# A change to a kernel

A Trainium2 kernel in raw Bass. Each change is traced through the code before it is run; then its result is given, and at the end why.

## The inputs

From the reference program:

~~~python
D_MODEL = 1024
BATCH = 1
SEQ = 256
DEPTH = 2
N_MIXERS = 3
HEAD_DIM = 64
DIFF_HEADS = D_MODEL // (2 * HEAD_DIM)
ATTN_QBLOCK = 128
DIL_HEADS = D_MODEL // HEAD_DIM
DIL_PATTERNS = ((128, 1), (512, 4), (2048, 16))
DIL_QBLOCK = 64
RWKV_HEADS = D_MODEL // HEAD_DIM
DECAY_LORA = 64
AAA_LORA = 64
GATE_LORA = 128
MEM_LEN = 256
XATT_HEADS = 4
D_FF = 2816
CONV_WIDTH = 3
ALPHA = (2 * DEPTH) ** 0.25
BETA = (8 * DEPTH) ** -0.25
LN_EPS = 1e-5
GN_EPS = 64e-5
NEG_INF = -1e30
N_A = len(range(0, DEPTH, N_MIXERS))
N_B = len(range(1, DEPTH, N_MIXERS))
N_C = len(range(2, DEPTH, N_MIXERS))
GRID_W = 64
CTX_LEN = 256
N_MIXERS_2 = 2
EPS = 1e-6
SSD_EXPAND = 2
D_INNER = SSD_EXPAND * D_MODEL
SSD_HEADDIM = 64
SSD_HEADS = D_INNER // SSD_HEADDIM
SSD_GROUPS = 8
SSD_HPG = SSD_HEADS // SSD_GROUPS
SSD_STATE = 128
SSD_CONV_K = 5
SSD_CHUNK = 64
SSD_GN = SSD_GROUPS * SSD_STATE
SSD_CONV_DIM = D_INNER + 2 * SSD_GN
SSD_PROJ_DIM = D_INNER + SSD_CONV_DIM + 2 * SSD_HEADS
def setup_inputs(seed=0):
    out = dict(first_inputs(seed))
    for name, value in second_inputs(seed + 1).items():
        if name != "x":
            out[name + "_2"] = value
    return out
def setup_inputs(seed=0):
    import zlib
    import numpy as np
    out = dict(_drawn_inputs(seed))
    spreads = {}
    factors = {'diff_lambda': 5.956, 'ssd_d_skip_2': 8.0}
    for name, (base, spread) in spreads.items():
        noise = np.random.default_rng([zlib.crc32(name.encode()), seed]).standard_normal(out[name].shape)
        drawn = base * np.exp(spread * noise) if base else spread * noise
        out[name] = jnp.asarray(drawn.astype(out[name].dtype))
    for name, factor in factors.items():
        out[name] = (out[name] * factor).astype(out[name].dtype)
    return out
~~~

## The kernel

This version passes the check below. Parts that the changes do not touch are left out, as marked.

~~~python
import math
from contextlib import ExitStack, contextmanager
import concourse.bass as bass
import numpy as np
from concourse import mybir
F32 = mybir.dt.float32
F32R = mybir.dt.float32r
I32 = mybir.dt.int32
ALU = mybir.AluOpType
ACT = mybir.ActivationFunctionType
AX = mybir.AxisListType
P = 128
D = 1024
T = 256
NT = T // P
KC = D // P
SLAB = 2048
RING = 4
# ... lines 19 to 31 left out
NEG = 1e30
DI = 2048
SH = 32
SG = 8
# ... lines 36 to 61 left out
FIRST = {}
_at = 0
for _name, _n in STAGES:
    FIRST[_name] = _at
# ... lines 66 to 69 left out
PT = {}
# ... lines 71 to 78 left out
ROW = {}
_at = 0
for _name, _n in [("lambda", 256), ("subln", 128), ("dt_bias", 64), ("a_log", 64), ("d_skip", 32)]:
    ROW[_name] = slice(_at, _at + _n)
    _at += _n
NROW = _at
LNROWS = 14
MORE_SEMS = ["in_ctx", "in_wdt", "mod_ready", "n_ready", "abs_ready", "e_ready", "dA_ready",
# ... lines 87 to 93 stand in the diff
        self.n, self.local, self.per, self.i = {}, {}, None, None
    def now(self, key):
        base = self.n.get(key, 0)
        if self.per is None:
            return base
        step = self.per.get(key, 0)
# ... lines 100 to 117 left out
    def took(self, name, k=1):
        return self.up(("took", name), k)
    def own(self, name):
        return self.up(("own", name))
    def filled(self, b):
        return self.up(("bank", b))
    def freed(self, b):
        return self.up(("freed", b))
def build(nc, slabs, x_in, xT_in, memT_in, ctx_in, pt_in, row_in, ln_in, wdt_in, out):
    with ExitStack() as ctx:
        def sb(name, shape, dt=F32):
            return ctx.enter_context(nc.sbuf_tensor(name, shape, dt))
# ... lines 130 to 133 left out
        S = {name: ctx.enter_context(nc.semaphore(name)) for name in SEMS}
        landed = [ctx.enter_context(nc.semaphore(f"slab_landed{s}")) for s in range(RING)]
        full = {r: [ctx.enter_context(nc.semaphore(f"full_{r}{b}")) for b in range(8)]
                for r in ("act", "dve")}
        free = {r: [ctx.enter_context(nc.semaphore(f"free_{r}{b}")) for b in range(8)]
                for r in ("act", "dve")}
        bank = [ctx.enter_context(nc.psum_tensor(f"bank{b}", [P, 512], F32)) for b in range(8)]
# ... lines 141 to 143 left out
        ring = sb("ring", [P, RING, SLAB])
# ... lines 145 to 147 left out
        xT = xt2[:, :, T:2 * T]
        sideT = xt2[:, :, 0:T]
        ident = sb("ident", [P, P])
        dist0 = sb("dist0", [P, 2 * T])
        dist_at = aligned()
        dist = sb("dist", [P, NT, 2 * T])
        tri_at = aligned()
        tri = sb("tri", [P, 4, NT, T])
        lnrow = sb("lnrow", [P, 2, D])
        pt = sb("pt", [P, NPT])
        row = sb("row", [P, NROW])
        small = sb("small", [P, 576])
        mod = sb("mod", [P, 2, 6, 8, 2])
        sc_in = sb("sc_in", [P, KC, 32])
        xlat = sb("xlat", [P, KC, T])
        arena_at = aligned()
        arena = sb("arena", [P, 28672])
        def cut(at, *dims):
            n = int(np.prod(dims))
            assert at + n <= 28672, (at, dims)
            v = arena[:, at:at + n]
            if len(dims) == 2:
                return v.rearrange("p (a b) -> p a b", a=dims[0])
            if len(dims) == 3:
                return v.rearrange("p (a b c) -> p a b c", a=dims[0], b=dims[1])
            return v
# ... lines 174 to 186 left out
        half16 = small[:, 136:152]
# ... lines 188 to 190 left out
        dtn = small[:, 312:568].rearrange("p (t h) -> p t h", t=4)
        epsb = small[:, 568:569]
        sub_col = small[:, 230:231]
        qscale = small[:, 184:192]
        tok_i = small[:, 192:200].bitcast(I32)
        tok_f = small[:, 200:206]
# ... lines 197 to 203 stand in the diff
        sS = xlat.rearrange("p a b -> p (a b)").rearrange("p (s c) -> p s c", s=2)
# ... lines 205 to 224 left out
        def part(name, at, *dims):
            return nc.alloc_sbuf_tensor_at(name, [P, *dims], F32R, offset=at)
        w_lo = part("w_lo", ring_at, RING, SLAB)
        w_hi = part("w_hi", arena_at + 4 * 20480, RING, SLAB)
        x_hi = part("x_hi", arena_at + 4 * 18432, KC, T)
# ... lines 230 to 233 left out
        h_lo = part("h_lo", arena_at + 4 * FC * T, FC, T)
        diff_i = cut(15360, 512).bitcast(I32)
        key_i = cut(15872, T).bitcast(I32)
# ... lines 237 to 244 stand in the diff
        cT = cut(12288, SG, T)
# ... lines 246 to 252 stand in the diff
        cact = cut(25088, 4, 512)
        xw = [cut(25088, 4, T), cut(26112, 4, T), sideT[:, 0:4, :], sideT[:, 4:8, :]]
        ring_y = [sideT[:, 0:2, :], sideT[:, 2:4, :]]
        ring_z = [sideT[:, 4:6, :], sideT[:, 6:8, :]]
# ... lines 257 to 262 left out
        yT_hi = part("yT_hi", arena_at, 16, T)
        yT_lo = part("yT_lo", arena_at + 4 * 18432, 16, T)
# ... lines 265 to 267 left out
        def half_slab(t, c):
# ... lines 269 to 287 stand in the diff
        diag = [cut(at, CONF_K, P) for at in (14336, 20480)]
# ... lines 289 to 297 left out
        def modulation(v, L, layer):
            v.wait_ge(full["dve"][4], L.filled(4))
            bias = pt[:, PT[f"ada_b{layer}"]].unsqueeze(2).to_broadcast([P, 48, 2])
            v.tensor_tensor(mod[:, layer, :, :, :].rearrange("p a c s -> p (a c) s"),
                            bank[4][:, 0:96].rearrange("p (a s) -> p a s", s=2), bias,
                            ALU.add).then_inc(free["dve"][4], 1)
            v.wait_ge(free["dve"][4], L.freed(4))
        def more_pool(pool, L, rstd, ln_rows, lo, los):
            def lo_half(c):
                pool.wait_ge(S["hi_ready"], L.took("hi_ready"))
                pool.tensor_tensor(half_slab(w_lo, c), half_slab(ring, c), half_of(c)[:, :, :].bitcast(F32),
                                   ALU.subtract).then_inc(S["lo_ready"], 1)
            def lo_swo(j):
                s = (FIRST["swo"] + j) % RING
                for h in range(2):
                    c = slice(h * SLAB // 2, (h + 1) * SLAB // 2)
                    pool.wait_ge(S["hi_ready"], L.took("hi_ready"))
                    pool.tensor_tensor(w_lo[:, s, c], ring[:, s, c], w_swo[j % 4][:, c].bitcast(F32),
                                       ALU.subtract).then_inc(S["lo_ready"], 1)
            def bias_load(k):
                pool.dma_start(lnrow[:, 1:2, :], ln_in[:, k:k + 1, :].to_broadcast([P, 1, D])
                               ).then_inc(S["in_ln"], 16)
            for c in range(4):
                lo_half(c)
            rstd()
# ... lines 323 to 330 stand in the diff
                                            (ALU.is_gt, 1), (ALU.is_gt, -1)]):
                pool.affine_select(out=tri[:, m, :, :], in_=tri[:, m, :, :], compare_op=op,
                                   fill=0.0, base=0, pattern=[[-sign * P, NT], [sign, T]],
                                   channel_multiplier=-sign).then_inc(S["consts"], 1)
# ... lines 335 to 343 stand in the diff
            lo("h0", 1)
# ... lines 345 to 371 left out
        def more_vector(v, L, step, network, split_x, by_chunks, norm_stats, norm_scale):
# ... lines 373 to 424 left out
            def rms_var(acc2, width):
                v.tensor_scalar(var2, acc2, 1.0 / width, EPS, ALU.mult, ALU.add) \
                    .then_inc(S["var_ready"], 1)
                v.wait_ge(S["var_ready"], L.own("var_ready"))
# ... lines 429 to 442 left out
            for q in range(4):
# ... lines 444 to 446 left out
                v.tensor_tensor(s_lo[:, ck, 0:T], sideT[:, ck, :], s_hi[:, 0, ck, :].bitcast(F32),
                                ALU.subtract).then_inc(S["c_split"], 1)
# ... lines 449 to 452 left out
            v.wait_ge(S["sq_ready"], L.took("sq_ready"))
# ... lines 454 to 457 left out
            v.wait_ge(S["sq_ready"], L.took("sq_ready"))
# ... lines 459 to 461 left out
            for q in range(4):
                v.wait_ge(free["act"][4 + q], marks["latT"][4 + q])
                ck = slice(2 * q, 2 * q + 2)
                step(v.tensor_copy(s_hi[:, 1, ck, :], xlat[:, ck, :]))
# ... lines 466 to 472 stand in the diff
                u, m, z, z2, s, e = tmp
                v.wait_ge(full["dve"][7], L.filled(7))
                v.tensor_tensor(u, bank[7][:, 0:256].rearrange("p (t h) -> p t h", t=4),
                                row[:, ROW["dt_bias"]].unsqueeze(1).to_broadcast([P, 4, 64]),
                                ALU.add).then_inc(free["dve"][7], 1)
                v.wait_ge(free["dve"][7], L.freed(7))
# ... lines 479 to 499 left out
            def sums_of_time():
                v.wait_ge(full["dve"][5], L.filled(5))
                v.tensor_copy(cumN, bank[5][:, 0:256]).then_inc(free["dve"][5], 1)
                v.wait_ge(free["dve"][5], L.freed(5))
                v.tensor_scalar(nac, cumN[:, 0:128].rearrange("p (t h) -> p t h", t=NT),
# ... lines 505 to 511 stand in the diff
                                     eN[:, 128:256].rearrange("p (t h) -> p t h", t=NT),
# ... lines 513 to 551 left out
            def heads4(ap):
                return ap.rearrange("p t (h e) -> p t h e", h=4)
            for g in range(4):
                states(g)
            for j in range(4):
# ... lines 557 to 562 left out
                ins.then_inc(free["dve"][j], 1)
# ... lines 564 to 598 stand in the diff
                v.wait_ge(S["y_hi"], L.took("y_hi"))
# ... lines 600 to 653 stand in the diff
            network("h0")
# ... lines 655 to 658 left out
            for j in range(KC):
                v.wait_ge(free["act"][j % 4], marks["pw1"][j % 4] + j // 4 + 1)
# ... lines 661 to 734 left out
        def more_scalar(a, L, copy_out, proj_T, proj_N, x_to_T, network, hi):
# ... lines 736 to 760 left out
            def hi_swo(j):
                g = FIRST["swo"] + j
                a.wait_ge(landed[g % RING], 16 * (g // RING + 1))
                for h in range(2):
                    c = slice(h * SLAB // 2, (h + 1) * SLAB // 2)
                    a.activation(w_swo[j % 4][:, c], ring[:, g % RING, c], ACT.Copy) \
                        .then_inc(S["hi_ready"], 1)
            def first_tap(dst, src, j):
                scw, scb = PT["scw"].start + 64 + j, PT["scb"].start + j
                return a.activation(dst, src, ACT.Identity, scale=pt[:, scw:scw + 1],
                                    bias=pt[:, scb:scb + 1])
# ... lines 772 to 774 left out
            for tt in range(NT):
                a.wait_ge(S["x_ready"], marks["x_ready"] + 2 * (tt + 1))
                a.activation(junk[tt], x[:, tt, :], ACT.Square, accum_out=sq[:, 1, tt:tt + 1]) \
                    .then_inc(S["sq_ready"], 1)
# ... lines 779 to 781 left out
            a.activation(expA, row[:, ROW["a_log"]], ACT.Exp).then_inc(S["a_step"], 1)
            for j in range(24 + 2):
                if j == 1:
                    copy_out(7, dtT[:, T:2 * T], bank[7][:, 0:T])
                if j < 24:
                    a.wait_ge(full["act"][j % 4], L.filled(j % 4))
                    first_tap(cpre[:, j % 4, :], bank[j % 4][:, :], j).then_inc(S["pre0_ready"], 1)
                    hi_half(j + 4)
                if j == 3:
                    a.wait_ge(S["abs_ready"], L.took("abs_ready"))
                    a.activation(tmp[5], tmp[4], ACT.Exp, scale=-1.0).then_inc(S["e_ready"], 1)
                if j >= 2:
# ... lines 794 to 801 stand in the diff
                if j == 7:
                    a.wait_ge(S["cum_ready"], L.took("cum_ready"))
# ... lines 804 to 817 stand in the diff
                    part = slice(c * T, (c + 1) * T)
                    first_tap(cpre[:, j, part], bank[j][:, part], 24 + 2 * j + c) \
                        .then_inc(S["pre0_ready" if c else "a_step"], 1)
# ... lines 821 to 823 left out
                a.wait_ge(free["dve"][j], marks["conv"][j] + 7)
                a.activation(cT[:, 2 * j:2 * j + 2, :], cpre[:, j, :].rearrange(
                    "p (c t) -> p c t", c=2), ACT.Silu).then_inc(
                        S["conv_done" if j == 3 else "a_step"], 1)
            for g in range(SG):
# ... lines 829 to 874 stand in the diff
            hi("h0", 1)
            def row_squares(n):
                for tt in range(NT):
                    for h in range(2):
                        c = slice(h * 512, (h + 1) * 512)
                        a.wait_ge(S["res_ready"], L.took("res_ready"))
                        a.activation(xn[n][:, tt, c], x[:, tt, c], ACT.Square, scale=1.0 / 32,
                                     accum_out=sq4[:, 2 * tt + h:2 * tt + h + 1]) \
                            .then_inc(S["sq_ready"], 1)
# ... lines 884 to 930 left out
        def more_tensor(pe, L, free_of, frees, fill, slab, begun, col_T, col_T_split, col_N, rows,
# ... lines 932 to 1024 left out
            for j in range(24 + 2):
# ... lines 1026 to 1034 left out
                if j == 2:
                    pe.wait_ge(S["dt_ready"], L.took("dt_ready"))
# ... lines 1037 to 1043 stand in the diff
                    pe.wait_ge(S["consts"], L.took("consts", 4))
                    for b_ in (5, 6):
                        pe.wait_ge(free_of(b_), frees(b_))
                    for n, (stream, masks) in enumerate([(2, (0, 1)), (0, (3, 2))]):
                        for tt in range(NT):
                            for d, mk in enumerate(masks):
                                at = n * 128 + tt * 64 + 32 * d
                                for st in range(NT):
                                    ins = pe.matmul(bank[5][:, at:at + 32],
                                                    tri[:, mk, st, tt * P:(tt + 1) * P],
# ... lines 1054 to 1062 stand in the diff
                if j >= 2:
                    k = j - 2
# ... lines 1065 to 1071 stand in the diff
            marks["xs"] = mark("act")
            for j in range(4):
# ... lines 1074 to 1078 left out
            for g in range(SG):
# ... lines 1080 to 1082 left out
                for d in range(2):
                    for st in range(NT):
                        ins = pe.matmul(bank[b][:, d * 256:(d + 1) * 256],
                                        bN[:, st, g * P:(g + 1) * P],
                                        xw[g % 4][:, 2 * d + st, :],
                                        start=(st == 0), stop=(st == NT - 1))
                fill(ins, b, "act")
            for b_ in (0, 1, 2, 3, 4, 5, 6, 7):
# ... lines 1091 to 1154 stand in the diff
                s = (FIRST["swo"] + j) % RING
                wh = w_swo[j % 4][:, :].rearrange("p (k c) -> p k c", k=2)
                wl = w_lo[:, s, :].rearrange("p (k c) -> p k c", k=2)
                t = slice(tt * P, (tt + 1) * P)
                for k in ks:
                    sh, sl = yT_hi[:, 2 * j + k, t], yT_lo[:, 2 * j + k, t]
                    first, end = j == 0 and k == 0, j == 7 and k == 1
                    for n, (st, w) in enumerate([(sh, wh), (sh, wl), (sl, wh)]):
                        for h in hs:
# ... lines 1164 to 1166 left out
                            begun(ins, begins and k == ks[0] and n == 0 and h == hs[0])
                            if end and n == 2:
# ... lines 1169 to 1182 stand in the diff
                swo_tile(7, 1, (0, 1), (h,), h == 0)
            to_T(xn[0], between=(0, 5))
            marks["xh0"] = mark("act")
# ... lines 1186 to 1226 left out
        marks = {}
# ... lines 1228 to 1238 left out
            def free_of(b):
                return free[last.get(b, "act")][b]
            def frees(b):
                return L.now((last.get(b, "act"), b))
            def fill(ins, b, first, then=None):
                ins.then_inc(full[first][b], 1)
                last[b] = then or first
                L.up((last[b], b))
# ... lines 1247 to 1250 left out
            def slab(stage, u, i=0):
                g = FIRST[stage] + u
                pe.wait_ge(landed[g % RING], 16 * (g // RING + 1) + i * 16)
                return ring[:, g % RING, :]
            def begun(ins, first, slabs=1):
                if first and slabs:
                    ins.then_inc(S["slab_begun"], slabs)
# ... lines 1258 to 1267 left out
            def col_N(stage, u, b, reader, src, i=0):
                w = slab(stage, u, i).rearrange("p (k c) -> p k c", k=KC)
                pe.wait_ge(free_of(b), frees(b))
                for tt in range(NT):
                    for k in range(KC):
                        ins = pe.matmul(bank[b][:, tt * 256:(tt + 1) * 256],
                                        src[:, k, tt * P:(tt + 1) * P], w[:, k, :],
                                        start=(k == 0), stop=(k == KC - 1))
                        begun(ins, tt == 0 and k == 0)
                fill(ins, b, reader)
# ... lines 1278 to 1779 left out
            def step(ins):
                ins.then_inc(S["v_step"], 1)
                v.wait_ge(S["v_step"], L.own("v_step"))
# ... lines 1783 to 2097 left out
            def copy_out(b, dst, src=None, **kw):
                a.wait_ge(full["act"][b], L.filled(b))
                a.activation(dst, bank[b][:, :] if src is None else src,
                             ACT.Copy if not kw else ACT.Identity, **kw).then_inc(free["act"][b], 1)
                L.freed(b)
# ... lines 2103 to 2401 left out
~~~

## The check

Each version is built for the chip and then run in the instruction-level simulator with its race detector on. The run must end, and the outputs must be finite and agree with the reference within bounds. A version can fail by a data race, a semaphore race, a deadlock, NaN or inf, wrong values, a read of memory that it has not written, or a refusal by the build. The simulator fills memory that was never written with NaN and refuses most reads of bytes that still belong to an earlier tile.

## Change 1, to the kernel above

~~~diff
--- before.py
+++ after.py
@@ -87,7 +87,8 @@
              "cum_ready", "ean_ready", "cact_ready", "conv_done", "xw_ready", "dec_ready",
              "m_ready", "m_used", "v_ready", "row_used", "out_ready", "qscale_ready",
              "sq_ready", "wdt_hi", "wdt_ready", "c_split", "pre0_ready", "dt_ready", "yz_ready",
-             "y_hi", "o_hi", "var_o", "rstd_o", "x_hi", "res_ready"]
+             "y_hi", "o_hi", "var_o", "rstd_o", "x_hi", "res_ready",
+             "ea_ready", "g_off", "h0_used", "y_split", "yy_ready", "ssq_ready"]
 class Ledger:
     def __init__(self, eng, sems):
         self.eng, self.sems = eng, sems
@@ -197,7 +198,7 @@
         sq = small[:, 206:210].rearrange("p (s t) -> p s t", s=2)
         var2 = small[:, 210:212]
         rstd2 = small[:, 212:214]
-        ssum = small[:, 214:230].rearrange("p (t g) -> p t g", t=NT)
+        dcol = small[:, 232:248]
         qT = cut(0, 8, T)
         kT = cut(2048, 8, T)
         vN = cut(4096, NT, D)
@@ -237,8 +238,8 @@
         res_i = cut(16128, T).bitcast(I32)
         far, near = cut(10240, T), cut(10496, T)
         block = ctx.enter_context(nc.Block())
-        xsN = cut(0, 4, DI)
-        xs_ctx, xs_lat = xsN[:, 0:2, :], xsN[:, 2:4, :]
+        xs_ctx = cut(0, NT, DI)
+        xsT = cut(4096, 16, T)
         bN = cut(8192, NT, D)
         xdt = cut(8192, 2, 2, 512)
         bT = cut(10240, SG, T)
@@ -246,7 +247,6 @@
         h0T = cut(14336, SG, 512)
         ctxN = cut(16384, NT, D)
         junk = [cut(at, D) for at in (10240, 11264, 12288)]
-        junk_y = cut(18432, 16, T)
         dtT = cut(22528, 512)
         xn2 = cut(23040, NT, D)
         cpre = cut(23040, 4, 512)
@@ -269,19 +269,21 @@
             s = (FIRST["sxb"] + c // 2) % RING
             return t[:, s, :].rearrange("p (k c) -> p k c", k=KC)[:, :, (c % 2) * P:(c % 2 + 1) * P]
         seg = cut(22528, 2, 768)
-        mT = cut(24064, 2, 768)
+        mT = [cut(24064, 768), cut(24832, 768), lnrow[:, 1, 0:768],
+              tri[:, 2:4, :, :].rearrange("p a b c -> p (a b c)")[:, 0:768]]
+        cea = [xT[:, 2 * i:2 * i + 2, :] for i in range(4)]
+        ea = [dist[:, i, :].rearrange("p (d t) -> p d t", d=2) for i in range(2)]
+        ssq = dist0[:, :]
         gT = cut(25600, 2, 768)
-        t1 = dist[:, 0, :]
-        t2 = dist[:, 1, :]
         dA = cut(27136, 4, 64)
         cumN = cut(27392, 256)
         eN = cut(27648, 256)
         nac = cut(27904, NT, 64)
-        acT = cut(28032, 256)
+        acT = part("acT", arena_at + 4 * 28032, T)
         expA = cut(28288, 64)
         wend = cut(28352, NT, 64)
         tmp = [cut(20480 + 256 * i, 4, 64) for i in range(6)]
-        pair_sum = cut(28480, 64)
+        pair_sum = part("pair_sum", arena_at + 4 * 28480, 64)
         sq4 = small[:, 206:210]
         uraw = cut(0, 8, 512)
         uT = cut(4096, KC, T)
@@ -323,8 +325,6 @@
             rstd()
             rstd(second=True)
             rstd(second=True)
-            pool.wait_ge(S["x_ready"], L.took("x_ready", 2 * NT))
-            bias_load(12)
             pool.memset(tri[:, :, :, :], 1.0).then_inc(S["g_step"], 1)
             pool.wait_ge(S["g_step"], L.own("g_step"))
             for m, (op, sign) in enumerate([(ALU.is_ge, 1), (ALU.is_ge, -1),
@@ -335,9 +335,26 @@
                 pool.wait_ge(S["consts"], L.own("consts"))
             for c in range(4, 32):
                 lo_half(c)
-            for j in range(6):
+            pool.memset(ssq, 0.0).then_inc(S["g_step"], 1)
+            pool.wait_ge(S["g_step"], L.own("g_step"))
+            def add_squares(g):
+                pool.wait_ge(S["yy_ready"], g + 1)
+                pool.tensor_tensor(ssq.rearrange("p (c t) -> p c t", c=2),
+                                   ssq.rearrange("p (c t) -> p c t", c=2), ring_z[g % 2], ALU.add) \
+                    .then_inc(S["ssq_ready"], 1)
+                pool.wait_ge(S["ssq_ready"], L.own("ssq_ready"))
+            for g in range(6):
+                add_squares(g)
+            lo_swo(0)
+            add_squares(6)
+            for j in range(1, 4):
                 lo_swo(j)
+            add_squares(7)
+            lo_swo(4)
+            lo_swo(5)
             rstd(second=True)
+            pool.wait_ge(S["x_ready"], L.took("x_ready", 2 * NT))
+            bias_load(12)
             lo_swo(6)
             lo_swo(7)
             lo("h0", 0)
@@ -466,7 +483,11 @@
                 v.tensor_tensor(s_lo[:, ck, T:2 * T], xlat[:, ck, :], s_hi[:, 1, ck, :].bitcast(F32),
                                 ALU.subtract).then_inc(S["x_split"], 1)
                 v.wait_ge(S["x_split"], L.own("x_split"))
-            v.tensor_tensor(pair_sum, ident[:, 0:64], ident[:, 64:128], ALU.add) \
+            skip = row[:, ROW["d_skip"]].rearrange("p (k s) -> p s k", s=2)
+            for h in range(2):
+                half_of_rows = slice(h * 64, (h + 1) * 64)
+                step(v.tensor_copy(dcol[half_of_rows, :], skip[half_of_rows, h, :]))
+            v.tensor_tensor(pair_sum[:, :], ident[:, 0:64], ident[:, 64:128], ALU.add) \
                 .then_inc(S["dt_ready"], 1)
             v.wait_ge(S["dt_ready"], L.own("dt_ready"))
             def steps_of_time():
@@ -505,7 +526,9 @@
                                 -1.0, None, ALU.mult).then_inc(S["cum_ready"], 1)
                 v.wait_ge(S["cum_ready"], L.own("cum_ready"))
                 v.wait_ge(full["dve"][6], L.filled(6))
-                v.tensor_copy(acT[0:64, :], bank[6][0:64, 0:T]).then_inc(free["dve"][6], 1)
+                step(v.tensor_copy(acT[:, :], bank[6][:, 0:T]))
+                v.tensor_tensor(acT[64:128, :], bank[6][64:128, 0:T], acT[64:128, :].bitcast(F32),
+                                ALU.subtract).then_inc(free["dve"][6], 1)
                 v.wait_ge(free["dve"][6], L.freed(6))
                 v.wait_ge(S["ean_ready"], L.took("ean_ready"))
                 step(v.tensor_tensor(wend, dtn[:, 0:2, :],
@@ -564,35 +587,57 @@
                 v.wait_ge(free["dve"][j], L.freed(j))
             for g in range(4, SG):
                 states(g)
-            step(v.tensor_scalar(tri[:, 0:2, :, :], tri[:, 0:2, :, :], 1.0, NEG, ALU.subtract,
-                                 ALU.mult))
             v.wait_ge(S["conv_done"], L.took("conv_done"))
+            def inputs_of(g):
+                v.wait_ge(full["dve"][6], L.filled(6))
+                for d in range(2):
+                    w = dtn[:, 2:4, 32 * d + 4 * g:32 * d + 4 * g + 4].unsqueeze(3) \
+                        .to_broadcast([P, NT, 4, 64])
+                    ins = v.tensor_tensor(
+                        xdt[:, g % 2, d, :].rearrange("p (t h e) -> p t h e", t=NT, h=4),
+                        bank[6][:, :].rearrange("p (t h e) -> p t h e", t=NT, h=4), w, ALU.mult)
+                    if d == 0:
+                        step(ins)
+                ins.then_inc(free["dve"][6], 1)
+                v.wait_ge(free["dve"][6], L.freed(6))
+            def masked_scores(g):
+                v.wait_ge(S["g_off"], L.took("g_off"))
+                for d in range(2):
+                    ins = v.tensor_tensor(
+                        gT[:, g % 2, 384 * d:384 * (d + 1)].rearrange("p (a b) -> p a b", a=3)[:, 0:3:2, :],
+                        bank[2][:, :].rearrange("p (a b) -> p a b", a=4)[:, 0:4:3, :],
+                        tri[:, d, 0, 0:P].unsqueeze(1).to_broadcast([P, 2, P]), ALU.mult)
+                    if d == 0:
+                        step(ins)
+                L.filled(2)
+                ins.then_inc(free["dve"][2], 1)
+                v.wait_ge(free["dve"][2], L.freed(2))
+            def head(q):
+                g = q // 4
+                if q % 4 == 0 and g:
+                    v.wait_ge(S["m_used"], g)
+                v.wait_ge(S["ea_ready"], L.took("ea_ready"))
+                step(v.tensor_tensor(cea[q % 4], ea[q % 2],
+                                     cT[:, g, :].unsqueeze(1).to_broadcast([P, 2, T]), ALU.mult))
+                v.wait_ge(free["act"][q % 2], marks["heads_act"][q % 2] + q // 2 + 1)
+                v.scalar_tensor_tensor(out=mT[q % 4], in0=seg[:, q % 2, :], scalar=1.0,
+                                       in1=gT[:, g % 2, :], op0=ALU.min, op1=ALU.mult) \
+                    .then_inc(S["m_ready"], 1)
+                v.wait_ge(S["m_ready"], L.own("m_ready"))
             def combine(g):
-                c4 = slice(g * 256, (g + 1) * 256)
-                y = ring_y[g % 2]
-                ea = eN[:, 0:128].rearrange("p (t h) -> p t h", t=NT)
-                for d, t in ((0, t1), (1, t2)):
-                    b = 5 + d
-                    v.wait_ge(full["dve"][b], L.filled(b))
-                    w = ea[:, :, 32 * d + 4 * g:32 * d + 4 * g + 4].unsqueeze(3) \
-                        .to_broadcast([P, NT, 4, 64])
-                    v.tensor_tensor(
-                t.rearrange("p (t h e) -> p t h e", t=NT, h=4),
-                bank[b][:, :].rearrange("p (t h e) -> p t h e", t=NT, h=4), w,
-                ALU.mult).then_inc(free["dve"][b], 1)
-                    v.wait_ge(free["dve"][b], L.freed(b))
-                step(v.tensor_tensor(t1, t1, t2, ALU.add))
-                v.wait_ge(full["dve"][4], L.filled(4))
-                v.tensor_tensor(y, bank[4][:, :].rearrange("p (t c) -> p t c", t=NT),
-                                t1.rearrange("p (t c) -> p t c", t=NT), ALU.add) \
-                                    .then_inc(free["dve"][4], 1)
-                v.wait_ge(free["dve"][4], L.freed(4))
-                w = row[:, ROW["d_skip"]][:, 4 * g:4 * g + 4].unsqueeze(1).unsqueeze(3) \
-                    .to_broadcast([P, NT, 4, 64])
-                step(v.tensor_tensor(t2.rearrange("p (t h e) -> p t h e", t=NT, h=4),
-                                     heads4(xs_lat[:, :, c4]), w, ALU.mult))
-                step(v.tensor_tensor(y, y, t2.rearrange("p (t c) -> p t c", t=NT), ALU.add))
-                v.wait_ge(free["act"][3], marks["heads_act"][3] + g + 1)
+                b, y = 4 + g % 2, ring_y[g % 2]
+                v.wait_ge(full["dve"][b], L.filled(b))
+                for c in range(2):
+                    ins = v.scalar_tensor_tensor(out=y[:, c, :], in0=xsT[:, 2 * g + c, :],
+                                                 scalar=dcol[:, 2 * g + c:2 * g + c + 1],
+                                                 in1=bank[b][:, c * T:(c + 1) * T],
+                                                 op0=ALU.mult, op1=ALU.add)
+                    if c == 0:
+                        step(ins)
+                ins.then_inc(free["dve"][b], 1)
+                v.wait_ge(free["dve"][b], L.freed(b))
+                zb = (3, 7)[g % 2]
+                v.wait_ge(free["act"][zb], marks["heads_act"][zb] + g // 2 + 1)
                 v.tensor_tensor(y, y, ring_z[g % 2], ALU.mult).then_inc(S["yz_ready"], 1)
                 v.wait_ge(S["yz_ready"], L.own("yz_ready"))
             def split_y(g):
@@ -600,54 +645,33 @@
                 snw = PT["snw"].start + 2 * g
                 for c in range(2):
                     ins = v.scalar_tensor_tensor(
-                        out=yT_lo[:, 2 * g + c, :], in0=bank[7][:, c * T:(c + 1) * T],
+                        out=yT_lo[:, 2 * g + c, :], in0=ring_y[g % 2][:, c, :],
                         scalar=pt[:, snw + c:snw + c + 1], in1=yT_hi[:, 2 * g + c, :].bitcast(F32),
                         op0=ALU.mult, op1=ALU.subtract)
                     if c == 0:
                         step(ins)
-                ins.then_inc(free["dve"][7], 1)
-                v.wait_ge(free["dve"][7], L.freed(7))
-            blocks = [(0, 0, 0, T, 0), (0, 1, P, T, 256), (1, 0, 0, P, 384), (1, 1, 0, T, 512)]
-            for q in range(SH + 2):
+                ins.then_inc(S["y_split"], 1)
+                v.wait_ge(S["y_split"], L.own("y_split"))
+            inputs_of(0)
+            masked_scores(0)
+            for q in range(SH + 5):
                 g, j = q // 4, q % 4
-                if q < SH:
-                    b = q % 2
-                    v.wait_ge(full["dve"][b], L.filled(b))
-                    for n, (d, st, lo, hi, at) in enumerate(blocks):
-                        ins = v.scalar_tensor_tensor(
-                            out=seg[:, q % 2, at:at + hi - lo],
-                            in0=bank[b][:, d * T + lo:d * T + hi],
-                            scalar=nac[:, st, 32 * d + q:32 * d + q + 1],
-                            in1=tri[:, d, st, lo:hi], op0=ALU.add, op1=ALU.min)
-                        if n < 3:
-                            step(ins)
-                        else:
-                            ins.then_inc(free["dve"][b], 1)
-                            v.wait_ge(free["dve"][b], L.freed(b))
-                    if j == 0:
-                        for d in range(2):
-                            w = dtn[:, 2:4, 32 * d + q:32 * d + q + 4].unsqueeze(3) \
-                                .to_broadcast([P, NT, 4, 64])
-                            step(v.tensor_tensor(
-                                xdt[:, g % 2, d, :].rearrange("p (t h e) -> p t h e", t=NT, h=4),
-                                heads4(xs_lat[:, :, g * 256:(g + 1) * 256]), w, ALU.mult))
                 if 1 <= q <= SH:
-                    k = q - 1
-                    v.wait_ge(S["dec_ready"], L.took("dec_ready"))
-                    if k == SH - 1:
-                        v.wait_ge(S["m_used"], L.took("m_used"))
-                    v.wait_ge(free["act"][2], marks["heads_act"][2] + k // 4 + 1)
-                    v.tensor_tensor(mT[:, k % 2, :], seg[:, k % 2, :],
-                                    gT[:, (k // 4) % 2, :], ALU.mult).then_inc(S["m_ready"], 1)
-                    v.wait_ge(S["m_ready"], L.own("m_ready"))
-                if q % 4 == 1 and q > 1:
-                    if g >= 2:
-                        split_y(g - 2)
-                    combine(g - 1)
-            split_y(SG - 1)
-            v.wait_ge(S["sq_ready"], L.took("sq_ready", SG))
-            step(v.tensor_reduce(var2, ssum, AX.X, ALU.add))
-            rms_var(var2, DI)
+                    head(q - 1)
+                if j == 0 and g >= 2:
+                    split_y(g - 2)
+                if j == 2:
+                    if g >= 1:
+                        combine(g - 1)
+                    if g + 1 < SG:
+                        inputs_of(g + 1)
+                if j == 3 and g + 1 < SG:
+                    masked_scores(g + 1)
+            v.wait_ge(full["dve"][6], L.filled(6))
+            v.tensor_scalar(sq[:, 0, :], bank[6][:, 0:NT], -2.0, None, ALU.mult) \
+                .then_inc(free["dve"][6], 1)
+            v.wait_ge(free["dve"][6], L.freed(6))
+            rms_var(sq[:, 0, :], DI)
             v.wait_ge(S["rstd_ready"], L.took("rstd_ready"))
             gains(0, 4, "nf0")
             residual(0, lambda tt: rms_tile(tt, xn[0]), by_row=rstd2)
@@ -794,8 +818,8 @@
                     k = j - 2
                     b = 4 + k % 4
                     if k < 16:
-                        copy_out(b, xsN[:, :, k * P:(k + 1) * P],
-                                 bank[b][:, :].rearrange("p (n c) -> p n c", n=4))
+                        copy_out(b, xs_ctx[:, :, k * P:(k + 1) * P],
+                                 bank[b][:, 0:256].rearrange("p (n c) -> p n c", n=2))
                     else:
                         copy_out(b, bN[:, :, (k - 16) * P:(k - 15) * P],
                                  bank[b][:, 0:256].rearrange("p (n c) -> p n c", n=2))
@@ -804,14 +828,10 @@
                     a.activation(eN, cumN, ACT.Exp).then_inc(S["ean_ready"], 1)
                 if j < 24:
                     a.wait_ge(free["dve"][j % 4], marks["conv"][j % 4] + j // 4 + 1)
-                    if j < 16:
-                        a.activation(cact[:, j % 4, :], cpre[:, j % 4, :], ACT.Silu) \
-                            .then_inc(S["cact_ready"], 1)
-                    else:
-                        a.activation(bT[:, j - 16, :], cpre[:, j % 4, T:2 * T], ACT.Silu) \
-                            .then_inc(S["a_step"], 1)
-                        a.activation(cact[:, j % 4, 0:T], cpre[:, j % 4, 0:T], ACT.Silu) \
-                            .then_inc(S["cact_ready"], 1)
+                    a.activation(cact[:, j % 4, 0:T], cpre[:, j % 4, 0:T], ACT.Silu) \
+                        .then_inc(S["cact_ready"], 1)
+                    a.activation(xsT[:, j, :] if j < 16 else bT[:, j - 16, :],
+                                 cpre[:, j % 4, T:2 * T], ACT.Silu).then_inc(S["a_step"], 1)
             for j in range(4):
                 a.wait_ge(full["act"][j], L.filled(j))
                 for c in range(2):
@@ -829,46 +849,60 @@
                 copy_out(4 + g % 4, h0T[:, g, :])
             def turned(g):
                 a.wait_ge(S["yz_ready"], L.took("yz_ready"))
-                for tt in range(NT):
-                    ins = a.activation(junk_y[:, 2 * g + tt, :], ring_y[g % 2][:, tt, :],
-                                       ACT.Square, accum_out=ssum[:, tt, g:g + 1])
-                    ins.then_inc(S["sq_ready" if tt else "a_step"], 1)
+                a.activation(ring_z[g % 2], ring_y[g % 2], ACT.Square).then_inc(S["yy_ready"], 1)
                 snw = PT["snw"].start + 2 * g
-                a.wait_ge(full["act"][7], L.filled(7))
                 for c in range(2):
-                    a.activation(yT_hi[:, 2 * g + c, :], bank[7][:, c * T:(c + 1) * T], ACT.Copy,
+                    a.activation(yT_hi[:, 2 * g + c, :], ring_y[g % 2][:, c, :], ACT.Copy,
                                  scale=pt[:, snw + c:snw + c + 1]) \
                         .then_inc(S["y_hi" if c else "a_step"], 1)
-            for q in range(SH):
-                g = q // 4
-                a.wait_ge(free["dve"][q % 2], marks["heads2"][q % 2] + q // 2 + 1)
-                a.activation(seg[:, q % 2, :], seg[:, q % 2, :], ACT.Exp) \
-                    .then_inc(S["dec_ready"], 1)
-                if q % 4 == 0:
-                    a.wait_ge(full["act"][2], L.filled(2))
-                    for n, (c0, c1, at) in enumerate([(0, 256, 0), (384, 512, 256), (0, 128, 384),
-                                                      (256, 512, 512)]):
-                        ins = a.activation(gT[:, g % 2, at:at + c1 - c0], bank[2][:, c0:c1],
-                                           ACT.Copy)
-                        if n == 3:
-                            ins.then_inc(free["act"][2], 1)
-                            L.freed(2)
-                        else:
-                            ins.then_inc(S["a_step"], 1)
-                if q % 4 == 1:
-                    a.wait_ge(full["act"][3], L.filled(3))
-                    a.activation(ring_z[g % 2],
-                                 bank[3][:, :].rearrange("p (t c) -> p t c", t=NT),
-                                 ACT.Silu).then_inc(free["act"][3], 1)
-                    L.freed(3)
-                if q % 4 == 3 and g >= 1:
+            def across_scores(g):
+                a.wait_ge(full["act"][2], L.filled(2))
+                a.activation(gT[:, g % 2, :].rearrange("p (a b) -> p a b", a=6)[:, 1:5:3, :],
+                             bank[2][:, P:3 * P].rearrange("p (a b) -> p a b", a=2), ACT.Copy) \
+                    .then_inc(S["g_off"], 1)
+            def gate_of(g):
+                zb = (3, 7)[g % 2]
+                a.wait_ge(full["act"][zb], L.filled(zb))
+                if g >= 2:
+                    a.wait_ge(S["ssq_ready"], g - 1)
+                a.activation(ring_z[g % 2], bank[zb][:, :].rearrange("p (c t) -> p c t", c=2),
+                             ACT.Silu).then_inc(free["act"][zb], 1)
+                L.freed(zb)
+            def decays(q):
+                b = q % 2
+                a.wait_ge(full["act"][b], L.filled(b))
+                if q >= 2:
+                    a.wait_ge(S["m_ready"], q - 1)
+                a.activation(ea[b], bank[b][:, :].rearrange("p (d t) -> p d t", d=2), ACT.Exp) \
+                    .then_inc(S["ea_ready"], 1)
+                for n, (d, st, lo, hi_, at) in enumerate([(0, 0, 0, T, 0), (0, 1, P, T, 256),
+                                                          (1, 0, 0, P, 384), (1, 1, 0, T, 512)]):
+                    ins = a.activation(seg[:, b, at:at + hi_ - lo], bank[b][:, d * T + lo:d * T + hi_],
+                                       ACT.Exp, bias=nac[:, st, 32 * d + q:32 * d + q + 1])
+                    if n == 3:
+                        ins.then_inc(free["act"][b], 1)
+                        L.freed(b)
+                    else:
+                        ins.then_inc(S["a_step"], 1)
+            across_scores(0)
+            for q in range(SH + 4):
+                g, j = q // 4, q % 4
+                if q < SH:
+                    decays(q)
+                if j == 3 and g + 1 < SG:
+                    across_scores(g + 1)
+                if j == 0 and g >= 1:
+                    gate_of(g - 1)
+                if j == 3 and g >= 1:
                     turned(g - 1)
-                if q == SH - 2:
+                if q == SH - 4:
                     hi_swo(0)
-            a.wait_ge(free["dve"][6], marks["inter"])
-            for j in range(1, 4):
-                hi_swo(j)
-            turned(SG - 1)
+                if q == SH:
+                    a.wait_ge(S["m_ready"], SH)
+                    hi_swo(1)
+                    a.wait_ge(S["h0_used"], 1)
+                    hi_swo(2)
+                    hi_swo(3)
             for j in range(4, 8):
                 hi_swo(j)
             hi("h0", 0)
@@ -1037,7 +1071,7 @@
                     pe.wait_ge(free_of(7), frees(7))
                     for t in range(4):
                         ins = pe.matmul(bank[7][:, t * 64:(t + 1) * 64], dtT[:, t * P:(t + 1) * P],
-                                        pair_sum, start=True, stop=True)
+                                        pair_sum[:, :].bitcast(F32), start=True, stop=True)
                     fill(ins, 7, "dve")
                 if j == 6:
                     pe.wait_ge(S["dA_ready"], L.took("dA_ready"))
@@ -1054,9 +1088,10 @@
                                                     dA[:, stream + st, 32 * d:32 * d + 32],
                                                     start=(st == 0), stop=(st == NT - 1))
                     fill(ins, 5, "dve")
-                    for d in range(2):
+                    for r in range(4):
+                        d = r % 2
                         for st in range(NT):
-                            ins = pe.matmul(bank[6][32 * d:32 * d + 32, 0:T],
+                            ins = pe.matmul(bank[6][32 * r:32 * r + 32, 0:T],
                                             dA[:, 2 + st, 32 * d:32 * d + 32], tri[:, d, st, :],
                                             start=(st == 0), stop=(st == NT - 1))
                     fill(ins, 6, "dve")
@@ -1065,7 +1100,7 @@
                     b = 4 + k % 4
                     pe.wait_ge(S["cact_ready"], L.took("cact_ready"))
                     pe.wait_ge(free_of(b), frees(b))
-                    for n in range(4 if k < 16 else 2):
+                    for n in range(2):
                         ins = pe.transpose(bank[b][:, n * P:(n + 1) * P],
                                            cact[:, k % 4, n * P:(n + 1) * P], ident[:, :])
                     fill(ins, b, "act")
@@ -1091,64 +1126,77 @@
                 pe.wait_ge(free_of(b_), frees(b_))
             pe.wait_ge(S["conv_done"], L.took("conv_done"))
             marks["heads2"], marks["heads_act"] = mark("dve"), mark("act")
-            def turn_y(g):
-                pe.wait_ge(S["yz_ready"], L.took("yz_ready"))
-                pe.wait_ge(free_of(7), frees(7))
-                for c in range(2):
-                    for tt in range(NT):
-                        ins = pe.transpose(bank[7][:, c * T + tt * P:c * T + (tt + 1) * P],
-                                           ring_y[g % 2][:, tt, c * P:(c + 1) * P], ident[:, :])
-                fill(ins, 7, "act", "dve")
-            for q in range(SH + 2):
+            def sums(q):
+                b = q % 2
+                pe.wait_ge(free_of(b), frees(b))
+                for d in range(2):
+                    r = 32 * d + q
+                    ins = pe.matmul(bank[b][:, d * T:(d + 1) * T],
+                                    pair_sum[:, r:r + 1].to_broadcast([P, P]), acT[:, :],
+                                    start=True, stop=True)
+                fill(ins, b, "act")
+            def gate_part(g, j):
+                zb, ch = (3, 7)[g % 2], j // 2
+                w = ring[:, (FIRST["sz"] + g) % RING, :].rearrange("p (k c) -> p k c", k=KC)
+                if j == 0:
+                    slab("sz", g)
+                    pe.wait_ge(free_of(zb), frees(zb))
+                for k in range(4 * (j % 2), 4 * (j % 2) + 4):
+                    ins = pe.matmul(bank[zb][:, ch * T:(ch + 1) * T], w[:, k, ch * P:(ch + 1) * P],
+                                    xlat[:, k, :], start=(k == 0), stop=(k == KC - 1))
+                    begun(ins, j == 0 and k == 0)
+                if j == 3:
+                    fill(ins, zb, "act")
+            def tokens_of(g):
+                pe.wait_ge(free_of(6), frees(6))
+                for tt in range(NT):
+                    for c in range(2):
+                        ins = pe.transpose(bank[6][:, tt * T + c * P:tt * T + (c + 1) * P],
+                                           xsT[:, 2 * g + c, tt * P:(tt + 1) * P], ident[:, :])
+                fill(ins, 6, "dve")
+            def scores_of(g):
+                pe.wait_ge(free_of(2), frees(2))
+                for st in range(NT):
+                    ins = pe.matmul(bank[2][:, st * T:(st + 1) * T],
+                                    bT[:, g, st * P:(st + 1) * P], cT[:, g, :],
+                                    start=True, stop=True)
+                fill(ins, 2, "act", "dve")
+            def two_heads(r):
+                g, c = r // 2, r % 2
+                b = 4 + g % 2
+                if c == 0:
+                    pe.wait_ge(free_of(b), frees(b))
+                pe.wait_ge(S["m_ready"], L.took("m_ready", 2))
+                for n, (d, st, lo, hi_, at) in enumerate([(0, None, 0, T, 0), (1, None, 0, T, 0),
+                                                          (0, 0, 0, T, 0), (1, 1, 0, T, 512),
+                                                          (0, 1, P, T, 256), (1, 0, 0, P, 384)]):
+                    for p in range(2):
+                        h = 2 * c + p
+                        e = h * 64 + (d if st is None else st) * 256
+                        ins = pe.matmul(bank[b][p * 64:(p + 1) * 64, c * T + lo:c * T + hi_],
+                                        h0T[:, g, e:e + 64] if st is None else
+                                        xdt[:, g % 2, d, e:e + 64],
+                                        cea[h][:, d, :] if st is None else
+                                        mT[h][:, at:at + hi_ - lo],
+                                        start=(n == 0), stop=(n == 5))
+                    if n == 1 and r == SH // 2 - 1:
+                        ins.then_inc(S["h0_used"], 1)
+                if c == 0:
+                    ins.then_inc(S["m_used"], 1)
+                else:
+                    fill(ins, b, "dve")
+            tokens_of(0)
+            scores_of(0)
+            for q in range(SH):
                 g, j = q // 4, q % 4
-                if q < SH:
-                    b = q % 2
-                    pe.wait_ge(free_of(b), frees(b))
-                    for d in range(2):
-                        r = 32 * d + q
-                        ins = pe.matmul(bank[b][:, d * T:(d + 1) * T],
-                                        ident[0:64, r:r + 1].to_broadcast([64, P]), acT[0:64, :],
-                                        start=True, stop=True)
-                    fill(ins, b, "dve")
-                    if j == 0:
-                        pe.wait_ge(free_of(2), frees(2))
-                        for st in range(NT):
-                            ins = pe.matmul(bank[2][:, st * T:(st + 1) * T],
-                                            bT[:, g, st * P:(st + 1) * P], cT[:, g, :],
-                                            start=True, stop=True)
-                        fill(ins, 2, "act")
-                    if j == 1:
-                        col_N("sz", g, 3, "act", xlat)
-                    if j == 3 and g >= 1:
-                        turn_y(g - 1)
-                if q >= 2:
-                    k = q - 2
-                    h, p = k % 4, k % 2
-                    pe.wait_ge(S["m_ready"], L.took("m_ready"))
-                    if h == 0:
-                        pe.wait_ge(free_of(4), frees(4))
-                    m = mT[:, p, :]
-                    for tt, parts in enumerate([[(0, 0, 0), (1, 0, 384), (1, 1, 512)],
-                                                [(0, 0, 128), (0, 1, 256), (1, 1, 640)]]):
-                        for n, (d, st, at) in enumerate(parts):
-                            xa = st * 256 + h * 64
-                            ins = pe.matmul(bank[4][:, tt * 256 + h * 64:tt * 256 + (h + 1) * 64],
-                                            m[:, at:at + P], xdt[:, (k // 4) % 2, d, xa:xa + 64],
-                                            start=(n == 0), stop=(n == 2))
-                    if h == 3:
-                        fill(ins, 4, "dve")
-                    elif k == SH - 3:
-                        ins.then_inc(S["m_used"], 1)
-                    if h == 0:
-                        for d in range(2):
-                            pe.wait_ge(free_of(5 + d), frees(5 + d))
-                            for tt in range(NT):
-                                ins = pe.matmul(bank[5 + d][:, tt * 256:(tt + 1) * 256],
-                                                cT[:, k // 4, tt * P:(tt + 1) * P],
-                                                h0T[:, k // 4, d * 256:(d + 1) * 256],
-                                                start=True, stop=True)
-                            fill(ins, 5 + d, "dve")
-            marks["inter"] = mark("dve")[6]
+                sums(q)
+                gate_part(g, j)
+                if j == 1 and g + 1 < SG:
+                    tokens_of(g + 1)
+                if j == 2 and g + 1 < SG:
+                    scores_of(g + 1)
+                if q % 2 and q >= 3:
+                    two_heads((q - 3) // 2)
             for b_ in (0, 1, 2, 3):
                 pe.wait_ge(free_of(b_), frees(b_))
             def swo_tile(j, tt, ks, hs, begins):
@@ -1169,14 +1217,24 @@
                                 fill(ins, 2 * tt + h, "dve")
             for j in range(6):
                 if j == 1:
-                    turn_y(SG - 1)
+                    two_heads(SH // 2 - 1)
+                if j == 5:
+                    pe.wait_ge(free_of(6), frees(6))
+                    pe.wait_ge(S["ssq_ready"], SG)
+                    for tt in range(NT):
+                        for c in range(2):
+                            ins = pe.matmul(bank[6][:, tt:tt + 1],
+                                            ssq[:, c * T + tt * P:c * T + (tt + 1) * P],
+                                            half16[:, 0:1], start=(c == 0), stop=(c == 1))
+                    fill(ins, 6, "dve")
                 pe.wait_ge(S["lo_ready"], L.took("lo_ready", 2))
+                pe.wait_ge(S["y_split"], L.took("y_split"))
                 for k in range(2):
                     for tt in range(NT):
                         swo_tile(j, tt, (k,), (0, 1), k == 0 and tt == 0)
-            pe.wait_ge(free_of(7), frees(7))
             for j in (6, 7):
                 pe.wait_ge(S["lo_ready"], L.took("lo_ready", 2))
+                pe.wait_ge(S["y_split"], L.took("y_split"))
                 swo_tile(j, 0, (0, 1), (0, 1), j == 6)
             swo_tile(6, 1, (0, 1), (0, 1), False)
             for h in range(2):
~~~

### Trace

1. Hunks in order.
- Six semaphores are added: `ea_ready`, `g_off`, `h0_used`, `y_split`, `yy_ready`, `ssq_ready`.
- `ssum` goes; `dcol = small[:, 232:248]` arrives.
- `xsN` is split into `xs_ctx` and a transposed `xsT`; `junk_y` goes.
- `mT` has four slots, two of them in `lnrow[:, 1]` and `tri[:, 2:4]`. `cea` lies in `xT`, `ea` in `dist`, `ssq` in `dist0`. `acT` and `pair_sum` become F32R.
- Pool: `bias_load(12)` moves later; `add_squares` is added among the `lo_swo` calls.
- Vector: `dcol` is built and `acT` is split into high and low halves. The head loop is rewritten with `inputs_of`, `masked_scores`, `head`, `combine` and `split_y`; the variance comes from bank 6.
- Scalar: the latent convolution goes to `xsT`/`bT`. `across_scores`, `gate_of`, `decays` and a new `turned` are added, and `hi_swo` moves.
- Tensor: bank 6 gets four row groups. `sums`, `gate_part`, `tokens_of`, `scores_of`, `two_heads` and the square sum are added; the swo loop waits on `y_split`.

2. Sum split. Bank 6 now holds directions 0,1,0,1 at rows 0, 32, 64 and 96. The copy fills `acT` with F32R values, and rows 64 to 127 become the exact value minus the rounded value. `pair_sum[p, r]` is one where p mod 64 equals r, so `pair_sum[:, r:r+1]` picks high plus low. For q=31, r is 31 or 63, inside 64 columns. This holds.

3. Do `seg` values overflow? `decays` takes Exp of the unmasked difference, so for masked pairs a large exponent may give +inf. The next operation is `op0=ALU.min` with `scalar=1.0`, and then a multiply by a masked `gT` of zero. The product is finite. Whether a transient inf is objected to cannot be read from the printed lines, and the sizes of `dtn` and `expA` are left out.

4. Slots of `mT` and `cea`. `head(4g)` waits for `m_used` at g. `two_heads(2(g-1))` supplies that increment after heads 4g-4 and 4g-3, which frees slots 0 and 1. Slots 2 and 3 are next written by `head(4g+2)` and `head(4g+3)`, in vector trips 4g+3 and 4g+4. In trip 4g+2, `combine(g-1)` has waited for the full count that `two_heads(2g-1)` gives. Both pairs of slots are ordered.

5. `ea` and `seg`. `decays(q)` waits for `m_ready` at q-1, so `head(q-2)`, the last reader of slot q%2, has finished. `head(q)` waits for `ea_ready` and then for the free count of bank q%2 at `q // 2 + 1`. For q=0 that is the first release, for q=31 the sixteenth. Closed.

6. Does the main loop have a cycle? At tensor q=4g+1, `sums` needs `decays(4g-1)`, which needs `m_ready` of 4g-2. Then `two_heads(2g-1)` needs 4g. The vector engine issues `head(4g-1)` in trip 4g, before `combine(g-1)`. The order is consistent.

7. Tail. `gate_of(7)` wants `ssq_ready` at 6, and pool runs `add_squares(0)` to `(5)` before `lo_swo(0)`. `hi_swo(2)` waits for `h0_used`, which comes from `two_heads(15)` before swo trip 1. Swo trip 0 needs only `lo_swo(0)` and `split_y(0)`. `add_squares(7)` needs `turned(7)`, which follows `hi_swo(3)`. No cycle here.

8. Output bank of `two_heads`. The first matmul covers all T columns, separately for partitions 0 to 63 and 64 to 127. The Trainium skill's PSUM page says that `first_mm` clears the bank over the quadrants written. The two halves are different quadrants, and the c=0 group is complete when c=1 starts. Accumulation is intact.

9. Bank 2 has two readers. `scores_of` ends with `fill(ins, 2, "act", "dve")`. The printed `fill` does `ins.then_inc(full[first][b], 1)`, so only `full["act"][2]` rises, and it expects the release from dve. Scalar waits for `full["act"][2]` and signals `g_off`; vector waits for `g_off`, reads and increments `free["dve"][2]`. The accesses themselves are ordered.

10. What does the bookkeeping line in `masked_scores` do? It reads:
`L.filled(2)`
`ins.then_inc(free["dve"][2], 1)`
`v.wait_ge(free["dve"][2], L.freed(2))`
The result of `L.filled(2)` is discarded. By `return self.up(("bank", b))` it raises the count that vector uses as the target of its waits on `full["dve"][2]`. `masked_scores` runs for g=0 before the loop and for g+1=1 to 7 inside it, eight times. `full["dve"][2]` receives none of these eight increments. The removed `split_y` had the same act-then-dve form on bank 7 and printed no `L.filled(7)`; it only called `L.freed(7)`.

11. Is bank 2 next filled for dve? `swo_tile` ends with `fill(ins, 2 * tt + h, "dve")`; tt=1, h=0 is bank 2. That raises `full["dve"][2]` by one. Suppose N earlier dve fills of bank 2: the semaphore reaches N+1. A vector wait in the usual form, `v.wait_ge(full["dve"][b], L.filled(b))`, asks for N+8+1. Nothing else raises it: vector cannot finish `residual(0, ...)`, and later stages depend on it. The body of `residual` is left out, but every printed vector wait on a dve fill has this form.

12. Could the ledger absorb the extra eight? `Ledger.up` is left out, but `now` shows a count per key, with a step only inside a repeated loop. The key names no reader, and the printed ledger object is passed per engine. Scalar's `L.filled(2)` in `across_scores` has its own wait and is matched by the act semaphore. Nothing printed undoes the vector count.

13. Variance. `ssq` is set to zero on pool before `add_squares(0)`; the matmul waits for `ssq_ready` at `SG`, eight increments. The factor `-2.0` relies on the value of `half16`, whose fill is left out. Removing the `sq_ready` wait goes with removing the eight `sq_ready` increments in `turned`. No hang arises here.

14. Weighing. The inf before `min` is possible but comes out finite. The count of bank 2 on vector is ahead by eight on every schedule, and the first dve use of that bank after the heads is the swo residual. The forecast is that vector waits there for ever and the run stops as a deadlock; the residual's unseen wait is the remaining doubt.

Verdict before the run: it deadlocks (chance of passing: 24 in 100).

### Result

The version produced NaN or inf.

~~~text
NonfiniteError: dt.float32@bank0_set:[[512, 128], [1, 256]]_acted has 7340 nonfinite elements, 22.39990234375%
~~~

## Trying a fix

Step 3 names it: bank 0's 128 by 256 Exp block of `decays` holds 8128 masked pairs; 7340 overflow before `op0=ALU.min`, 22.4 percent of 32768. The exponent must be clamped before Exp, from `cumN`. Steps 10 to 12's surplus `L.filled(2)` must go too, or vector waits eight too high.

~~~diff
--- before.py
+++ after.py
@@ -89,5 +89,5 @@
              "sq_ready", "wdt_hi", "wdt_ready", "c_split", "pre0_ready", "dt_ready", "yz_ready",
              "y_hi", "o_hi", "var_o", "rstd_o", "x_hi", "res_ready",
-             "ea_ready", "g_off", "h0_used", "y_split", "yy_ready", "ssq_ready"]
+             "ea_ready", "g_off", "h0_used", "y_split", "yy_ready", "ssq_ready", "gap_ready"]
 class Ledger:
     def __init__(self, eng, sems):
@@ -610,5 +610,4 @@
                     if d == 0:
                         step(ins)
-                L.filled(2)
                 ins.then_inc(free["dve"][2], 1)
                 v.wait_ge(free["dve"][2], L.freed(2))
@@ -878,11 +877,12 @@
                 for n, (d, st, lo, hi_, at) in enumerate([(0, 0, 0, T, 0), (0, 1, P, T, 256),
                                                           (1, 0, 0, P, 384), (1, 1, 0, T, 512)]):
-                    ins = a.activation(seg[:, b, at:at + hi_ - lo], bank[b][:, d * T + lo:d * T + hi_],
-                                       ACT.Exp, bias=nac[:, st, 32 * d + q:32 * d + q + 1])
-                    if n == 3:
-                        ins.then_inc(free["act"][b], 1)
-                        L.freed(b)
-                    else:
-                        ins.then_inc(S["a_step"], 1)
+                    cum = 64 * st + 32 * d + q
+                    a.activation(seg[:, b, at:at + hi_ - lo], bank[b][:, d * T + lo:d * T + hi_],
+                                 ACT.Relu, scale=-1.0, bias=cumN[:, cum:cum + 1]) \
+                        .then_inc(S["gap_ready"], 1)
+                a.wait_ge(S["gap_ready"], 4 * (q + 1))
+                a.activation(seg[:, b, :], seg[:, b, :], ACT.Exp, scale=-1.0) \
+                    .then_inc(free["act"][b], 1)
+                L.freed(b)
             across_scores(0)
             for q in range(SH + 4):
~~~

`Relu` of `cumN` minus the bank is never negative, so Exp of its negative is at most one; allowed pairs keep their value. The wait for `4 * (q + 1)` covers Relu before Exp, and the bank's release still follows Exp, as `head` expects. Risks are a left-out reuse of `cumN`, the value of `half16`, and tail races that the NaN check hid. The vector's count of bank 2 now matches its fills, so passing is more likely than not. Chance of passing: 72 in 100.

The patched version passed the check.

The run confirms that the clamped exponent and the count without `L.filled(2)` pass together; it was not made on a chip. Neither the clamp nor the removal of `L.filled(2)` ran alone. The surplus in the count is in the printed lines; that a wait uses it rests on left-out `residual` lines. The patch cures the overflow. In each head the four direct Exps into `seg` become four Relus, a wait and one Exp over the whole slot. "from `cumN`" is one choice, not a need: the replaced kernel added `nac` on vector before its minimum.

## Why change 1 failed

The check's own rule decides: a version can fail by NaN or inf, also in an intermediate, as here in the result of an Exp activation. Before the change, `op0=ALU.add, op1=ALU.min` against a `tri` of 0 and -1e30 bounded the exponent. By the code's arithmetic, min(inf, 1) times a masked zero is finite, so only the checker objects; not run on a chip. The second rule: `L.filled` belongs only with a fill that raises the semaphore which that engine waits on.

The trace in hindsight. Step 3 found the overflow but set it aside because the product is finite, and said that an objection to a transient inf "cannot be read from the printed lines". The check lists NaN or inf as a failure by itself, beside its demand that the outputs be finite. The removed lines `tri[:, 0:2, :, :], 1.0, NEG` and `op1=ALU.min` showed a bound before Exp. Masked sums over up to 127 steps were never estimated. Step 14 then ranked the inf as harmless, below a wait that comes only after all heads.

The count in steps 10 to 12 holds on the printed lines. The deadlock drawn from it remains likely and was never run, since the inf stopped the simulator first and the patched version deletes that line.

To carry over. When a mask or bound is moved from before an Exp to after it, work out the exponent on the masked side: a later minimum makes the product finite but does not stop a check that rejects inf in the intermediate.
